# A change to a kernel

A Trainium2 kernel in Tile. Each change is traced through the code before it is run; then its result is given, and at the end why.

## The inputs

From the reference program:

~~~python
D_MODEL = 2048
BATCH = 1
SEQ = 256
DEPTH = 1
CHUNK = 64
Q_BLOCK = 128
HEAD_DIM = 128
N_SB_HEADS = 8
N_DIFF_HEADS = 4
SB_WIDTH = N_SB_HEADS * HEAD_DIM
DIFF_WIDTH = N_DIFF_HEADS * 2 * HEAD_DIM
D_MIX = SB_WIDTH + DIFF_WIDTH
IN_COLS = 3 * SB_WIDTH + 3 * DIFF_WIDTH
ROPE_THETA = 10000.0
N_GROUPS = 4
EXPERTS_PER_GROUP = 8
N_EXPERTS = N_GROUPS * EXPERTS_PER_GROUP
D_EXPERT = 512
TOP_K_INNER = 2
NORM_EPS = 1e-6
NEG_INF = -1e30
kernel_name = "hybrid_stickbreak_diffattn_hmoe"
_drawn_inputs = setup_inputs
def setup_inputs(seed: int = 0) -> dict:
    key = jax.random.key(seed)
    ks = jax.random.split(key, 20)
    f32 = jnp.float32
    nrm = lambda k, shape, sc: (jax.random.normal(k, shape, f32) * sc)
    return {
        "x": nrm(ks[0], (BATCH, SEQ, D_MODEL), 1.0),
        "attn_norm_gain": 1.0 + nrm(ks[1], (DEPTH, D_MODEL), 0.02),
        "w_in": nrm(ks[2], (DEPTH, D_MODEL, IN_COLS), D_MODEL ** -0.5),
        "sb_norm_gain": 1.0 + nrm(ks[3], (DEPTH, HEAD_DIM), 0.02),
        "diff_lambda_q1": nrm(ks[4], (DEPTH, HEAD_DIM), 0.1),
        "diff_lambda_k1": nrm(ks[5], (DEPTH, HEAD_DIM), 0.1),
        "diff_lambda_q2": nrm(ks[6], (DEPTH, HEAD_DIM), 0.1),
        "diff_lambda_k2": nrm(ks[7], (DEPTH, HEAD_DIM), 0.1),
        "diff_subln_gain": 1.0 + nrm(ks[8], (DEPTH, 2 * HEAD_DIM), 0.02),
        "w_out": nrm(ks[9], (DEPTH, D_MIX, D_MODEL), D_MIX ** -0.5),
        "ffn_norm_gain": 1.0 + nrm(ks[10], (DEPTH, D_MODEL), 0.02),
        "w_group_router": nrm(ks[11], (DEPTH, D_MODEL, N_GROUPS), D_MODEL ** -0.5),
        "b_group_router": nrm(ks[12], (DEPTH, N_GROUPS), 0.01),
        "w_expert_router": nrm(ks[13], (DEPTH, D_MODEL, N_EXPERTS), D_MODEL ** -0.5),
        "b_expert_router": nrm(ks[14], (DEPTH, N_EXPERTS), 0.01),
        "w_gate": nrm(ks[15], (DEPTH, N_EXPERTS, D_MODEL, D_EXPERT), D_MODEL ** -0.5),
        "w_up": nrm(ks[16], (DEPTH, N_EXPERTS, D_MODEL, D_EXPERT), D_MODEL ** -0.5),
        "w_down": nrm(ks[17], (DEPTH, N_EXPERTS, D_EXPERT, D_MODEL), D_EXPERT ** -0.5),
        "final_norm_gain": 1.0 + nrm(ks[18], (D_MODEL,), 0.02),
    }
def setup_inputs(seed=0):
    import zlib
    import numpy as np
    out = dict(_drawn_inputs(seed))
    spreads = {}
    factors = {'diff_lambda_q1': 3.294,
     'diff_subln_gain': 10.604,
     'b_group_router': 14.504,
     'b_expert_router': 22.578,
     'final_norm_gain': 8.046,
     'sb_norm_gain': 6.074,
     'ffn_norm_gain': 4.51}
    for name, (base, spread) in spreads.items():
        noise = np.random.default_rng([zlib.crc32(name.encode()), seed]).standard_normal(out[name].shape)
        drawn = base * np.exp(spread * noise) if base else spread * noise
        out[name] = __import__('jax').numpy.asarray(drawn.astype(out[name].dtype))
    for name, factor in factors.items():
        out[name] = (out[name] * factor).astype(out[name].dtype)
    return out
~~~

## The kernel

This version passes the check below. Parts that the changes do not touch are left out, as marked.

~~~python
import math
from collections import deque
from contextlib import ExitStack
import numpy as np
import concourse.bacc as bacc
import concourse.bass as bass
import concourse.tile as tile
from concourse import mybir
from concourse._compat import with_exitstack
from concourse.bass import ds
from concourse.bass_utils import run_bass_kernel_spmd
F32 = mybir.dt.float32
F32R = mybir.dt.float32r
BF = mybir.dt.bfloat16
I32 = mybir.dt.int32
AF = mybir.ActivationFunctionType
OP = mybir.AluOpType
AX = mybir.AxisListType
PSUM = bass.MemoryType.PSUM
P = 128
T = 256
D = 2048
KC = D // P
NB = 4
HD = 128
NSB, NDF = 8, 4
NG, EG, NE = 4, 8, 32
F = 512
C = 64
NA, NBR, NCR = 8, 4, 7
EPS = 1e-6
NEG = -1e30
LAM_INIT = 0.8 - 0.6 * math.exp(-0.3 * 0)
CHUNK = 64
def _layout(*cols):
    at, lo = {}, 0
    for n, w in cols:
        at[n] = (lo, lo + w)
        lo += w
    return at, lo
# ... lines 41 to 44 left out
def _constants():
    cs = [np.zeros((P, w), np.float32) for w in (_W1, _W2, _W3, _W4)]
    def put(name, a):
        for c, at in zip(cs, (_C1, _C2, _C3, _C4)):
            if name in at:
                c[:, at[name][0]:at[name][1]] = np.asarray(a, np.float32)
# ... lines 51 to 55 left out
    put("wt4", np.broadcast_to(np.tile(np.arange(NG, 0, -1), 2), (P, 2 * NG)))
# ... lines 57 to 62 left out
    put("cos", np.tile(np.cos(ang).T, (2, 1)))
    put("sin", np.tile(np.sin(ang).T, (2, 1)))
    return cs
@with_exitstack
def block_kernel(ctx: ExitStack, tc: tile.TileContext, a: dict, out: bass.AP):
    nc = tc.nc
    sync, act, dve, pe, pool = nc.sync, nc.scalar, nc.vector, nc.tensor, nc.gpsimd
    scale = 1.0 / math.sqrt(HD)
    con = ctx.enter_context(tc.tile_pool(name="con", bufs=1))
    ring_a = ctx.enter_context(tc.tile_pool(name="ring_a", bufs=NA))
    def slot(pl):
        return pl.tile([P, 2048], F32, tag="slot", name="slot")
    s_attn = ExitStack()
    s_p1 = ExitStack()
    xt = s_p1.enter_context(tc.tile_pool(name="xt", bufs=1))
    wsp = s_p1.enter_context(tc.tile_pool(name="wsp", bufs=3))
    acc_ps = s_p1.enter_context(tc.tile_pool(name="acc_ps", bufs=4, space=PSUM))
    at = s_attn.enter_context(tc.tile_pool(name="at", bufs=2))
    at_ps = s_attn.enter_context(tc.tile_pool(name="at_ps", bufs=4, space=PSUM))
    smallp = con.tile([P, 2 * KC + 3], F32, name="smallp")
    act.dma_start(smallp, a["gains"])
    ga, gsb, gdf = smallp[:, :KC], smallp[:, KC:KC + 1], smallp[:, KC + 1:KC + 3]
    gfp = smallp[:, KC + 3:]
    c1 = con.tile([P, _W1], F32, name="c1")
    c2 = at.tile([P, _W2], F32, name="c2", bufs=1)
    x2 = con.tile([P, 2, D], F32, name="x2")
    rbias = con.tile([P, NG + NE], F32, name="rbias")
    g32 = con.tile([32, 64], F32, name="g32")
    def K(name):
        lo, hi = _C1[name] if name in _C1 else _C2[name]
        return (c1 if name in _C1 else c2)[:, lo:hi]
    ident = K("ident")
    xTf = [slot(ring_a).rearrange("p (k t) -> p k t", k=8) for _ in range(2)]
    xh = xt.tile([P, KC, T], F32R, tag="th", name="xh")
    xl = xt.tile([P, KC, T], F32R, tag="tl", name="xl")
    def load_x(k0, k1):
        xs = xTf[k0 // 8][:, k0 % 8:k0 % 8 + k1 - k0]
        sync.dma_start(xs, a["xT"][:, k0:k1])
        for i in range(k1 - k0):
            c = k0 + i
            act.activation(xh[:, c], xs[:, i], AF.Copy, scale=ga[:, c:c + 1])
            dve.scalar_tensor_tensor(xl[:, c], xs[:, i], ga[:, c:c + 1], xh[:, c].bitcast(F32),
                                     op0=OP.mult, op1=OP.subtract)
    half_c = con.tile([P, 8], F32, name="half_c")
    pool.memset(half_c, -0.5)
    def rstd_of(dst, ss, n):
        dve.tensor_scalar(dst, ss, 1.0 / n, EPS, op0=OP.mult, op1=OP.add)
        pool.tensor_tensor(dst, dst, half_c[:, :dst.shape[1]], op=OP.pow)
    def ps4():
        return at_ps.tile([P, 512], F32, tag="ps", name="ps")
    rs1 = con.tile([P, 2], F32, name="rs1")
    rsb = at.tile([P, T], F32, name="rsb", bufs=1)
    cosr = at.tile([P, T], F32, name="cosr", bufs=1)
    sinr = at.tile([P, 2, T], F32, name="sinr", bufs=1)
    nlam = con.tile([P, 1], F32, name="nlam")
    ss1 = con.tile([P, 2], F32, name="ss1")
# ... lines 119 to 132 left out
    def x_loads():
        sync.dma_start(x2, a["x"].rearrange("(t p) d -> p t d", p=P))
        sync.dma_start(c1, a["consts1"])
    def more_loads():
# ... lines 137 to 150 left out
        lsum = con.tile([P, 2], F32, name="lsum")
# ... lines 152 to 154 left out
        lexp = con.tile([P, 2], F32, name="lexp")
# ... lines 156 to 158 left out
    def gain_rows(dst, ps, b):
        for i in range(8):
            pe.matmul(ps[:, i * 64:(i + 1) * 64], ident[:32, 8 * b + i:8 * b + i + 1].to_broadcast([32, P]),
                      g32, start=True, stop=True)
        act.activation(dst, ps, AF.Copy)
    bg = deque()
    def step():
        while bg:
            try:
                next(bg[0])
                return
            except StopIteration:
                bg.popleft()
    def stream(w, col, use, before=lambda u: None, split=False):
        for u in range(4):
            before(u)
            w_s = slot(ring_a)
            first = w is a["w_in"] and col == 0
            n = 2 if first and u == 0 else 1
            for i in range(n):
                k0, k1 = 4 * i // n, 4 * (i + 1) // n
                if first:
                    load_x(4 * u + k0, 4 * u + k1)
                sync.dma_start(w_s.rearrange("p (k n) -> p k n", k=4)[:, k0:k1],
                               w[u * 512 + k0 * P:u * 512 + k1 * P, col:col + 512]
                               .rearrange("(k p) n -> p k n", p=P))
            for hf in range(2):
                wh = wsp.tile([P, 2, 512], F32R, name="wh")
                wl = wsp.tile([P, 2, 512], F32R, name="wl")
                src = w_s[:, hf * 1024:(hf + 1) * 1024].rearrange("p (k n) -> p k n", k=2)
                if split:
                    v = src.rearrange("p k (a m h d) -> p (k a) m h d", a=2, m=2, h=2)
                    o = [z.rearrange("p k (a h m d) -> p (k a) h m d", a=2, m=2, h=2) for z in (wh, wl)]
                    for h in range(2):
                        act.activation(o[0][:, :, h], v[:, :, :, h], AF.Copy)
                        dve.tensor_sub(o[1][:, :, h], v[:, :, :, h], o[0][:, :, h].bitcast(F32))
                else:
                    act.activation(wh, src, AF.Copy)
                    dve.tensor_sub(wl, src, wh.bitcast(F32))
                for j in range(2):
                    use(4 * u + 2 * hf + j, wh[:, j], wl[:, j])
                step()
    def acc2():
        return [acc_ps.tile([P, 512], F32, tag="acc", name="acc") for _ in range(2)]
    def project(w, col, lh, ll, before=lambda u: None):
        accs = acc2()
        def use(k, wh, wl):
            for t in range(2):
                tt = slice(t * P, (t + 1) * P)
                pe.matmul(accs[t], lh[:, k, tt], wh, start=k == 0, stop=False)
                pe.matmul(accs[t], lh[:, k, tt], wl, start=False, stop=False)
                pe.matmul(accs[t], ll[:, k, tt], wh, start=False, stop=k == KC - 1)
        stream(w, col, use, before)
        return accs
    def project_T(col, split, before=lambda u: None):
        accs = acc2()
        def use(k, wh, wl):
            for i in range(4):
                o = accs[i // 2][:, (i % 2) * T:(i % 2 + 1) * T]
                bh, bl = (z[:, i * P:(i + 1) * P] for z in (wh, wl))
                pe.matmul(o, bh, xh[:, k], start=k == 0 and i % 2 == 0, stop=False, skip_group_check=True)
                pe.matmul(o, bl, xh[:, k], start=False, stop=False, skip_group_check=True)
                pe.matmul(o, bh, xl[:, k], start=False, stop=k == KC - 1 and i % 2 == 1,
                          skip_group_check=True)
        stream(a["w_in"], col, use, before, split)
        return [p.rearrange("p (i t) -> p i t", i=2) for p in accs]
    def rows(col):
        accs = project(a["w_in"], col, xh, xl)
        r = at.tile([P, 2, 512], F32, name="v")
        act.activation(r[:, 0], accs[0], AF.Copy, scale=rs1[:, 0:1])
        dve.tensor_scalar_mul(r[:, 1], accs[1], rs1[:, 1:2])
        return r
    def bcr(v):
        return v[:, None, :].to_broadcast([P, 2, T])
    def cols_T(accs, name):
        r = at.tile([P, 4, T], F32, name=name, bufs=2 if name == "q" else 1)
        for b in range(2):
            dve.tensor_tensor(r[:, 2 * b:2 * b + 2], accs[b], bcr(rsb), op=OP.mult)
        return r
    def rope_T(accs, name):
        r = at.tile([P, 4, T], F32, name=name, bufs=2 if name == "q" else 1)
        for b in range(2):
            o = r[:, 2 * b:2 * b + 2]
            s = at.tile([P, 2, T], F32, name="rope", bufs=1)
            dve.tensor_tensor(o, accs[b], bcr(cosr), op=OP.mult)
            for h in range(2):
                dve.tensor_tensor(s[:, h], accs[b][:, 1 - h], sinr[:, h], op=OP.mult)
            dve.tensor_add(o, o, s)
        return r.rearrange("p (a h) t -> p a h t", a=2)
    mixT = at.tile([P, KC, T], F32, name="mixT", bufs=1)
    def add_mask(p, mask):
        diag = p[:, :3 * P].rearrange("p (a b) -> p a b", a=3)[:, 0:3:2]
        dve.tensor_tensor(diag, diag, mask[:, None, :].to_broadcast([P, 2, P]), op=OP.add)
    def a_T(av):
        p = ps4()
        for i in range(3):
            pe.transpose(p[:, i * P:(i + 1) * P], av[:, i * P:(i + 1) * P], ident)
        s = at.tile([P, 3, P], F32, name="aT")
        dve.tensor_copy(s.rearrange("p a b -> p (a b)"), p[:, :3 * P])
        return s
    def normed(po, n, width):
        o = at.tile([P, n, width], F32, name="o")
        act.activation(o.rearrange("p a b -> p (a b)"), po, AF.Copy)
        sq = at.tile([P, n, width], F32, name="sq", bufs=1)
        dve.tensor_tensor(sq, o, o, op=OP.mult)
        rs = at.tile([P, n], F32, name="rs")
        dve.tensor_reduce(rs, sq, axis=AX.X, op=OP.add)
        rstd_of(rs, rs, width)
        dve.tensor_tensor(o, o, rs[:, :, None].to_broadcast([P, n, width]), op=OP.mult)
        return o
    def sb_scores(q, k, c):
        p = ps4()
        pe.matmul(p[:, :P], q[:, c, :P], k[:, c, :P], start=True, stop=True)
        pe.matmul(p[:, P:3 * P], q[:, c, P:], k[:, c], start=True, stop=True)
        add_mask(p, K("mstrict"))
        sg = at.tile([P, 3 * P], F32, name="sg")
        kp = at.tile([P, 3 * P], F32, name="kp")
        act.activation(kp, p[:, :3 * P], AF.Sigmoid, scale=-scale)
        act.activation(sg, p[:, :3 * P], AF.Sigmoid, scale=scale)
        r = at.tile([P, 3 * P + 1], F32, name="r")
        dve.memset(r[:, 3 * P:], 1.0)
        for lo, hi in ((0, P), (P, 3 * P)):
            rv = kp[:, lo:hi][:, ::-1]
            dve.tensor_tensor_scan(r[:, lo:hi][:, ::-1], rv, rv, 1.0, op0=OP.mult, op1=OP.bypass)
        dve.tensor_tensor(sg, sg, r[:, 1:], op=OP.mult)
        return sg
    def sb_values(po, aT, v, c, hh):
        vc = slice(c * HD, (c + 1) * HD)
        o0 = po[:, (2 * hh) * P:(2 * hh + 1) * P]
        o1 = po[:, (2 * hh + 1) * P:(2 * hh + 2) * P]
        pe.matmul(o0, aT[:, 0], v[:, 0, vc], start=True, stop=True)
        pe.matmul(o1, aT[:, 1], v[:, 0, vc], start=True, stop=False)
        pe.matmul(o1, aT[:, 2], v[:, 1, vc], start=False, stop=True)
# ... lines 292 to 298 left out
        po = ps4()
# ... lines 300 to 306 left out
        pt = ps4()
# ... lines 308 to 310 left out
    def df_scores(q, k, hl):
# ... lines 312 to 320 left out
        for m in range(2):
            p = ps[m]
            add_mask(p, K("mchunk"))
            mx = at.tile([P, 2], F32, name="mx")
# ... lines 325 to 327 left out
            e = at.tile([P, 3 * P], F32, name="sg" if m == 0 else "kp")
            sm = at.tile([P, 2], F32, name="sm%d" % m)
# ... lines 330 to 343 left out
    def df_probs(q, k, aTs):
        a0 = df_scores(q, k, 0)
        yield
        a1 = df_scores(q, k, 1)
        yield
        yield
        aTs.append(a_T(a0))
        yield
        aTs.append(a_T(a1))
    def df_values(aT, v, hl):
        po = ps4()
        vc = slice(hl * 256, hl * 256 + 256)
        pe.matmul(po[:, :256], aT[:, 0], v[:, 0, vc], start=True, stop=True)
        pe.matmul(po[:, 256:], aT[:, 1], v[:, 0, vc], start=True, stop=False)
        pe.matmul(po[:, 256:], aT[:, 2], v[:, 1, vc], start=False, stop=True)
        return normed(po, 2, 256)
    def df_mix(o, h):
        pt = ps4()
        for f in range(2):
            for t in range(2):
                i = 2 * f + t
                pe.transpose(pt[:, i * P:(i + 1) * P], o[:, t, f * P:(f + 1) * P], ident)
        for f in range(2):
            dve.tensor_scalar(mixT[:, NSB + 2 * h + f], pt[:, f * 256:(f + 1) * 256],
                              gdf[:, f:f + 1], 1.0 - LAM_INIT, op0=OP.mult, op1=OP.mult)
    def df_out(aTs, v, h):
        o0 = df_values(aTs[0], v, 0)
        yield
        o1 = df_values(aTs[1], v, 1)
        yield
        df_mix(o0, h)
        yield
        df_mix(o1, h + 1)
    def drain():
        while bg:
            step()
    for g in range(2):
        c0 = g * 512
        if g == 0:
            qa = project_T(c0, False)
            norms = row_norms()
            more = more_loads()
            def before(u):
                if u == 2:
                    x_loads()
                    next(more)
                    next(norms)
                if u == 3:
                    next(norms, None)
                    next(more, None)
# ... lines 394 to 414 left out
    mh = xt.tile([P, KC, T], F32R, tag="th", name="mh")
    ml = xt.tile([P, KC, T], F32R, tag="tl", name="ml")
    def mix_split(c):
        act.activation(mh[:, c:c + 2], mixT[:, c:c + 2], AF.Copy)
        dve.tensor_sub(ml[:, c:c + 2], mixT[:, c:c + 2], mh[:, c:c + 2].bitcast(F32))
    def out_before(u):
        if u < 2:
            for c in range(6 * u, 6 * u + 6, 2):
                mix_split(c)
        elif u == 3:
            drain()
            mix_split(12)
            mix_split(14)
    first_out = project(a["w_out"], 0, mh, ml, out_before)
    s_attn.close()
    s_rt = ExitStack()
    hpl = ctx.enter_context(tc.tile_pool(name="hpl", bufs=1, reuse_waits="tile", side="right"))
    ring_b = ctx.enter_context(tc.tile_pool(name="ring_b", bufs=NBR, reuse_waits="tile", side="right"))
    rt = s_rt.enter_context(tc.tile_pool(name="rt", bufs=1, reuse_waits="tile"))
    rt_ps = s_rt.enter_context(tc.tile_pool(name="rt_ps", bufs=1, space=PSUM, reuse_waits="tile"))
    hp_ = hpl.tile([P, 2, KC, P], F32, name="hp")
    wr = rt.tile([P, KC, NG + NE], F32, name="wr")
    c4 = rt.tile([P, _W4], F32, name="c4")
# ... lines 438 to 440 left out
    ss2 = con.tile([P, 2, NB], F32, name="ss2")
    lg = [rt_ps.tile([P, NG + NE], F32, name="lg%d" % t) for t in range(2)]
    def pt2():
        return rt_ps.tile([P, 512], F32, tag="pt", name="pt", bufs=2)
    def logits(b, accs):
        gf = rt.tile([P, 512], F32, name="gf", bufs=2)
        sync.dma_start(gf, a["ffn_gain"][:, b * 512:(b + 1) * 512].to_broadcast([P, 512]))
        yield
        hT = rt.tile([P, 2, 4, P], F32, name="hrT")
        for t in range(2):
            xb = x2[:, t, b * 512:(b + 1) * 512]
            dve.tensor_tensor(xb, xb, accs[t], op=OP.add)
            sq = rt.tile([P, 512], F32, name="sq2")
            act.activation(sq, xb, AF.Square, accum_out=ss2[:, t, b:b + 1])
        yield
        for t in range(2):
            pt = pt2()
            for i in range(4):
                pe.transpose(pt[:, i * P:(i + 1) * P], x2[:, t, b * 512 + i:(b + 1) * 512:4], ident)
            act.activation(hT[:, t].rearrange("p a b -> p (a b)"), pt, AF.Copy)
        for t in range(2):
            dve.tensor_tensor(hp_[:, t, 4 * b:4 * b + 4],
                              x2[:, t, b * 512:(b + 1) * 512].rearrange("p (q k) -> p k q", k=4),
                              gf.rearrange("p (q k) -> p k q", k=4), op=OP.mult)
        yield
        for t in range(2):
            for i in range(4):
                c = 4 * b + i
                pe.matmul(lg[t], hT[:, t, i], wr[:, c], start=c == 0, stop=c == KC - 1)
    for b in range(NB):
        lgen = logits(b, first_out) if not b else None
        if b:
            acc_next = []
            lgen = logits(b, acc_next)
            next(lgen)
            acc_next += project(a["w_out"], b * 512, mh, ml)
        else:
            next(lgen)
        bg.append(lgen)
    drain()
    rst = con.tile([P, 2], F32, name="rst")
    sst = con.tile([P, 2], F32, name="sst")
    dve.tensor_reduce(sst, ss2, axis=AX.X, op=OP.add)
    rstd_of(rst, sst, D)
    def small(name, *shape, dt=F32, pl=rt):
        return pl.tile([P] + list(shape), dt, name=name)
    def bc(v, n):
        return v[:, :, None].to_broadcast([P, v.shape[1], n])
    LG = small("LG", 2, NG)
    LE = small("LE", 2, NE)
    for t in range(2):
        dve.scalar_tensor_tensor(LG[:, t], lg[t][:, :NG], rst[:, t:t + 1], rbias[:, :NG], op0=OP.mult, op1=OP.add)
        dve.scalar_tensor_tensor(LE[:, t], lg[t][:, NG:], rst[:, t:t + 1], rbias[:, NG:], op0=OP.mult, op1=OP.add)
# ... lines 494 to 496 left out
    dve.tensor_reduce(em, e8, axis=AX.X, op=OP.max)
    dve.tensor_reduce(gm, LG, axis=AX.X, op=OP.max)
    ex = small("ex", 2 * NG, EG)
    ge = small("ge", 2, NG)
    dve.tensor_tensor(ex, e8, bc(em, EG), op=OP.subtract)
    dve.tensor_tensor(ge, LG, bc(gm, NG), op=OP.subtract)
    act.activation(ex, ex, AF.Exp)
    key = small("key", 2, NG)
    dve.tensor_tensor(key, LG, bc(gm, NG), op=OP.is_ge)
    dve.tensor_tensor(key, key, c4[:, P:].rearrange("p (t n) -> p t n", t=2), op=OP.mult)
    km = small("km", 2)
    dve.tensor_reduce(km, key, axis=AX.X, op=OP.max)
    oh = small("oh", 2, NG)
    dve.tensor_tensor(oh, key, bc(km, NG), op=OP.is_equal)
    es = small("es", 2 * NG)
    dve.tensor_reduce(es, ex, axis=AX.X, op=OP.add)
# ... lines 513 to 529 left out
    M = small("M", 2, NE, dt=BF)
# ... lines 531 to 548 left out
        dve.tensor_reduce(gs, ge, axis=AX.X, op=OP.add)
        gv = small("gv", 2)
        dve.tensor_reduce(gv, ge, axis=AX.X, op=OP.max)
# ... lines 552 to 564 left out
    S0 = con.tile([P, 2, P], F32, name="S0")
# ... lines 566 to 572 left out
    ring_c = ctx.enter_context(tc.tile_pool(name="ring_c", bufs=NCR, reuse_waits="tile"))
    wk = ctx.enter_context(tc.tile_pool(name="wk", bufs=1, reuse_waits="tile"))
    m_ps = ctx.enter_context(tc.tile_pool(name="m_ps", bufs=2, space=PSUM, reuse_waits="tile"))
    gu_ps = ctx.enter_context(tc.tile_pool(name="gu_ps", bufs=1, space=PSUM, reuse_waits="tile"))
    y_ps = ctx.enter_context(tc.tile_pool(name="y_ps", bufs=4, space=PSUM, reuse_waits="tile"))
    order = [ring_b] * NBR + [ring_a] * NA + [ring_c] * NCR
    units = [0]
    def next_slot():
        units[0] += 1
        return slot(order[(units[0] - 1) % len(order)])
    def unit(src, view=lambda s: s):
        s = next_slot()
        sync.dma_start(view(s), src)
        return s
    def ps_m():
        return m_ps.tile([P, 512], F32, tag="m", name="m")
    def gather_mat(sels):
        S = wk.tile([P, 2, P], F32, name="S")
        for lo, io, rcol, _ in sels:
            for t in range(2):
                dve.tensor_scalar(S[:, t, lo:lo + io.shape[1]], io, rcol(t), rst[:, t:t + 1],
                                  op0=OP.is_equal, op1=OP.mult)
        return S
    def scatter_mat(sels, fill=None):
        cS = wk.tile([P, 2, P], F32, name="cS")
        for lo, io, rcol, wcol in sels:
            for t in range(2):
                dve.tensor_scalar(cS[:, t, lo:lo + io.shape[1]], io, rcol(t), wcol(t),
                                  op0=OP.is_equal, op1=OP.mult)
        if fill:
            dve.memset(cS[:, :, fill:], 0.0)
        p = ps_m()
        for t in range(2):
            pe.transpose(p[:, t * P:(t + 1) * P], cS[:, t], ident)
        cT = wk.tile([P, 2, P], F32, name="cT", bufs=2)
        act.activation(cT.rearrange("p a b -> p (a b)"), p[:, :2 * P], AF.Copy)
        return cT
    def gather(S, b):
        hT = wk.tile([P, 4, P], F32, name="hT", bufs=4)
        p = ps_m()
        for i in range(4):
            for t in range(2):
                pe.matmul(p[:, i * P:(i + 1) * P], hp_[:, t, 4 * b + i], S[:, t], start=t == 0, stop=t == 1)
        d = hT.rearrange("p a b -> p (a b)")
        if b % 2:
            act.activation(d, p, AF.Copy)
        else:
            dve.tensor_copy(d, p)
        return hT
    def hidden_T(pg, pu):
        sg = wk.tile([P, F], F32, tag="row", name="sg", bufs=2)
        act.activation(sg, pg, AF.Silu)
        dve.tensor_tensor(sg, sg, pu, op=OP.mult)
        p = ps_m()
        for i in range(4):
            pe.transpose(p[:, i * P:(i + 1) * P], sg[:, i * P:(i + 1) * P], ident)
        hid = wk.tile([P, 4, P], F32, name="hid")
        act.activation(hid.rearrange("p a b -> p (a b)"), p, AF.Copy)
        return hid
    def scatter(cT, py, nb, n0=0, n1=512):
        Y = wk.tile([P, 512], F32, tag="row", name="Y", bufs=2)
        act.activation(Y[:, n0:n1], py[:, n0:n1], AF.Copy)
        for t in range(2):
            p = ps_m()
            pe.matmul(p[:, n0:n1], cT[:, t], Y[:, n0:n1], start=True, stop=True)
            xb = x2[:, t, nb * 512 + n0:nb * 512 + n1]
            dve.tensor_tensor(xb, xb, p[:, n0:n1], op=OP.add)
    def gate_up(ps, lhs, w, e, b):
        ws = [unit(w[e + i, b * 512:(b + 1) * 512].rearrange("(p k) f -> p (k f)", k=4)) for i in range(2)]
        for kk in range(4):
            for i in range(2):
                pe.matmul(ps[C * i:C * i + C], lhs[:, kk, C * i:C * i + C], ws[i][:, kk * F:(kk + 1) * F],
                          start=b == 0 and kk == 0, stop=b == 3 and kk == 3)
    fss = wk.tile([P, 2, 2 * NB], F32, name="fss")
    frs = wk.tile([P, 2], F32, name="frs")
    gfin = [None]
    fo = [None, None]
    def final_gain(b):
        gain_rows(gfin[0][:, b * 512:(b + 1) * 512], ps_m(), b)
    def final_block(n0, n1, i):
        for t in range(2):
            s = slice(n0, n1)
            act.activation(fo[t][:, s], x2[:, t, s], AF.Square, accum_out=fss[:, t, i:i + 1])
            dve.tensor_tensor(fo[t][:, s], x2[:, t, s], gfin[0][:, s], op=OP.mult)
    def final_store(n):
        dve.tensor_reduce(frs, fss[:, :, :n], axis=AX.X, op=OP.add)
        rstd_of(frs, frs, D)
        for t in range(2):
            for h in range(2):
                s = slice(h * 1024, (h + 1) * 1024)
                if t == 1 and h == 0:
                    act.activation(fo[t][:, s], fo[t][:, s], AF.Copy, scale=frs[:, t:t + 1])
                else:
                    dve.tensor_scalar_mul(fo[t][:, s], fo[t][:, s], frs[:, t:t + 1])
                sync.dma_start(out[t * P:(t + 1) * P, s], fo[t][:, s])
    def sels_of(e):
        return [(C * i, K("iota")[:, :C], lambda t, i=i: r1[:, t, e + i:e + i + 1],
                 lambda t, i=i: cw[:, t, e + i:e + i + 1]) for i in range(2)]
    hT = [None] * 4
    done = []
    for e in range(0, NE, 2):
        last = e == NE - 2
        pg = gu_ps.tile([P, F], F32, name="pg")
        pu = gu_ps.tile([P, F], F32, name="pu")
        for b in range(4):
            if not e:
                hT[b] = gather(S0, b)
            gate_up(pg, hT[b], a["w_gate"], e, b)
            if done:
                scatter(done[0], done[1][b], b)
        cT = scatter_mat(sels_of(e))
        if last:
            gfin[0] = next_slot()
        for b in range(4):
            gate_up(pu, hT[b], a["w_up"], e, b)
            if last:
                final_gain(b)
        S = None if last else gather_mat(sels_of(e + 2))
        hid = hidden_T(pg, pu)
        py = [y_ps.tile([P, 512], F32, tag="y", name="y") for _ in range(NB)]
        if not last:
            for k in range(4):
                ws = [unit(a["w_down"][e + i, k * P:(k + 1) * P]) for i in range(2)]
                for nb in range(NB):
                    for i in range(2):
                        pe.matmul(py[nb][C * i:C * i + C], hid[:, k, C * i:C * i + C],
                                  ws[i][:, nb * 512:(nb + 1) * 512], start=k == 0, stop=k == 3)
                hT[k] = gather(S, k)
            done = [cT, py]
            continue
        cuts = ((0, 512), (512, 1024), (1024, 1536), (1536, 1792), (1792, 2048))
        wds = [[unit(a["w_down"][e + i, :, n0:n1].rearrange("(k p) n -> p k n", p=P),
                     lambda s: s[:, :4 * (n1 - n0)].rearrange("p (k n) -> p k n", k=4)) for i in range(2)]
               for n0, n1 in cuts]
        fo[0], fo[1] = next_slot(), next_slot()
        for j, (n0, n1) in enumerate(cuts):
# ... lines 709 to 714 left out
            scatter(cT, py[nb], nb, o, o + n)
            final_block(n0, n1, j)
    final_store(5)
    n_max = nc.values_load(nmax_i[0:1, 0:1], min_val=0, max_val=T)
    with tc.If(n_max > C):
        cnt = wk.tile([P, 1], F32, name="cnt")
        dve.memset(cnt, 0.0)
        with tc.For_i(0, NE, 1) as ev:
            sel = wk.tile([P, NE], F32, name="sel")
            dve.tensor_scalar(sel, K("eiota"), cnt, None, op0=OP.is_equal)
            rc = wk.tile([P, 2], F32, name="rc")
            wc = wk.tile([P, 2], F32, name="wc")
            sc = wk.tile([P, NE], F32, name="sc")
# ... lines 728 to 733 left out
            for sh, n in ((C, P), (P, T - C - P)):
                dve.tensor_scalar_add(rc, rc, -float(sh))
                sels = [(0, K("iota")[:, :n], lambda t: rc[:, t:t + 1], lambda t: wc[:, t:t + 1])]
                S = gather_mat(sels)
                if n < P:
                    dve.memset(S[:, :, n:], 0.0)
                cT = scatter_mat(sels, n if n < P else None)
                pg = gu_ps.tile([P, F], F32, name="pg")
                pu = gu_ps.tile([P, F], F32, name="pu")
# ... lines 743 to 752 left out
                py = [y_ps.tile([P, 512], F32, tag="y", name="y") for _ in range(NB)]
# ... lines 754 to 762 left out
        gfin[0], fo[0], fo[1] = (slot(ring_a) for _ in range(3))
# ... lines 764 to 768 left out
    def c(a):
        return np.ascontiguousarray(a)
# ... lines 771 to 800 left out
def kernel(**inputs):
    arrays = _arrays(inputs)
    nc = bacc.Bacc("TRN2", target_bir_lowering=False, num_devices=1)
    aps = {n: nc.dram_tensor("in_" + n, v.shape, mybir.dt.from_np(v.dtype), kind="ExternalInput").ap()
           for n, v in arrays.items()}
    out = nc.dram_tensor("out_0_dram", (T, D), F32, kind="ExternalOutput").ap()
    with tile.TileContext(nc) as tc:
        block_kernel(tc, aps, out)
    r = run_bass_kernel_spmd(nc, [{"in_" + n: v for n, v in arrays.items()}], core_ids=[0])
    return r.results[0]["out_0_dram"].reshape(1, T, D)
~~~

## The check

Each version is built for the chip and then run in the instruction-level simulator with its race detector on. The run must end, and the outputs must be finite and agree with the reference within bounds. A version can fail by a data race, a semaphore race, a deadlock, NaN or inf, wrong values, a read of memory that it has not written, or a refusal by the build. The simulator fills memory that was never written with NaN and refuses most reads of bytes that still belong to an earlier tile. Tile gives a tile its slot at its first write; tiles of one tag take their slots in the order in which the code first writes them, while other ready work may be reordered; a deadlock over slots is found when the kernel is built. The race detector takes semaphore waits and drains, with what follows from them, as order. Queue order serves between TensorE's matmuls and transposes, except in the row-tile case below; on another engine it does not order a compute instruction's write after an earlier compute instruction's read, whatever the distance. It also counts as data races, when nothing orders them, two engines on one PSUM bank and 32-partition quadrant, reads included; two matmuls from different row tiles of one tiling mode into one bank and quadrant; and two Pool instructions in which different Q7 cores both read or both write the same 16 partitions, the cores being counted from each operand's start partition. A wait on an engine's compute instruction covers its earlier compute instructions. Most reads of SBUF or PSUM bytes last written under another tensor's name are refused, padding included.

## Change 1, to the kernel above

~~~diff
--- before.py
+++ after.py
@@ -27,7 +27,7 @@
 NG, EG, NE = 4, 8, 32
 F = 512
 C = 64
-NA, NBR, NCR = 8, 4, 7
+NA, NBR, NCR = 8, 5, 6
 EPS = 1e-6
 NEG = -1e30
 LAM_INIT = 0.8 - 0.6 * math.exp(-0.3 * 0)
@@ -93,15 +93,21 @@
         return (c1 if name in _C1 else c2)[:, lo:hi]
     ident = K("ident")
     xTf = [slot(ring_a).rearrange("p (k t) -> p k t", k=8) for _ in range(2)]
-    xh = xt.tile([P, KC, T], F32R, tag="th", name="xh")
-    xl = xt.tile([P, KC, T], F32R, tag="tl", name="xl")
+    def quarters(name):
+        h, l = [], []
+        for i in range(4):
+            h.append(xt.tile([P, 4, T], F32R, tag="h%d" % i, name=name + "h"))
+            l.append(xt.tile([P, 4, T], F32R, tag="l%d" % i, name=name + "l"))
+        return h, l
+    xh, xl = quarters("x")
     def load_x(k0, k1):
         xs = xTf[k0 // 8][:, k0 % 8:k0 % 8 + k1 - k0]
         sync.dma_start(xs, a["xT"][:, k0:k1])
         for i in range(k1 - k0):
             c = k0 + i
-            act.activation(xh[:, c], xs[:, i], AF.Copy, scale=ga[:, c:c + 1])
-            dve.scalar_tensor_tensor(xl[:, c], xs[:, i], ga[:, c:c + 1], xh[:, c].bitcast(F32),
+            h, l = xh[c // 4][:, c % 4], xl[c // 4][:, c % 4]
+            act.activation(h, xs[:, i], AF.Copy, scale=ga[:, c:c + 1])
+            dve.scalar_tensor_tensor(l, xs[:, i], ga[:, c:c + 1], h.bitcast(F32),
                                      op0=OP.mult, op1=OP.subtract)
     half_c = con.tile([P, 8], F32, name="half_c")
     pool.memset(half_c, -0.5)
@@ -169,61 +175,61 @@
                 return
             except StopIteration:
                 bg.popleft()
-    def stream(w, col, use, before=lambda u: None, split=False):
+    def unit_parts(w, u, col, split=False, pieces=1, ahead=lambda k0, k1: None):
+        w_s = slot(ring_a)
+        for i in range(pieces):
+            k0, k1 = 4 * i // pieces, 4 * (i + 1) // pieces
+            ahead(4 * u + k0, 4 * u + k1)
+            sync.dma_start(w_s.rearrange("p (k n) -> p k n", k=4)[:, k0:k1],
+                           w[u * 512 + k0 * P:u * 512 + k1 * P, col:col + 512]
+                           .rearrange("(k p) n -> p k n", p=P))
+        for hf in range(2):
+            wh = wsp.tile([P, 2, 512], F32R, name="wh")
+            wl = wsp.tile([P, 2, 512], F32R, name="wl")
+            src = w_s[:, hf * 1024:(hf + 1) * 1024].rearrange("p (k n) -> p k n", k=2)
+            if split:
+                v = src.rearrange("p k (a m h d) -> p (k a) m h d", a=2, m=2, h=2)
+                o = [z.rearrange("p k (a h m d) -> p (k a) h m d", a=2, m=2, h=2) for z in (wh, wl)]
+                for h in range(2):
+                    act.activation(o[0][:, :, h], v[:, :, :, h], AF.Copy)
+                    dve.tensor_sub(o[1][:, :, h], v[:, :, :, h], o[0][:, :, h].bitcast(F32))
+            else:
+                act.activation(wh, src, AF.Copy)
+                dve.tensor_sub(wl, src, wh.bitcast(F32))
+            yield hf, wh, wl
+    def stream(col, use, before, split=False):
         for u in range(4):
             before(u)
-            w_s = slot(ring_a)
-            first = w is a["w_in"] and col == 0
-            n = 2 if first and u == 0 else 1
-            for i in range(n):
-                k0, k1 = 4 * i // n, 4 * (i + 1) // n
-                if first:
-                    load_x(4 * u + k0, 4 * u + k1)
-                sync.dma_start(w_s.rearrange("p (k n) -> p k n", k=4)[:, k0:k1],
-                               w[u * 512 + k0 * P:u * 512 + k1 * P, col:col + 512]
-                               .rearrange("(k p) n -> p k n", p=P))
-            for hf in range(2):
-                wh = wsp.tile([P, 2, 512], F32R, name="wh")
-                wl = wsp.tile([P, 2, 512], F32R, name="wl")
-                src = w_s[:, hf * 1024:(hf + 1) * 1024].rearrange("p (k n) -> p k n", k=2)
-                if split:
-                    v = src.rearrange("p k (a m h d) -> p (k a) m h d", a=2, m=2, h=2)
-                    o = [z.rearrange("p k (a h m d) -> p (k a) h m d", a=2, m=2, h=2) for z in (wh, wl)]
-                    for h in range(2):
-                        act.activation(o[0][:, :, h], v[:, :, :, h], AF.Copy)
-                        dve.tensor_sub(o[1][:, :, h], v[:, :, :, h], o[0][:, :, h].bitcast(F32))
-                else:
-                    act.activation(wh, src, AF.Copy)
-                    dve.tensor_sub(wl, src, wh.bitcast(F32))
+            first = {"pieces": 1 + (u == 0), "ahead": load_x} if col == 0 else {}
+            for hf, wh, wl in unit_parts(a["w_in"], u, col, split, **first):
                 for j in range(2):
                     use(4 * u + 2 * hf + j, wh[:, j], wl[:, j])
                 step()
     def acc2():
         return [acc_ps.tile([P, 512], F32, tag="acc", name="acc") for _ in range(2)]
-    def project(w, col, lh, ll, before=lambda u: None):
-        accs = acc2()
-        def use(k, wh, wl):
-            for t in range(2):
-                tt = slice(t * P, (t + 1) * P)
-                pe.matmul(accs[t], lh[:, k, tt], wh, start=k == 0, stop=False)
-                pe.matmul(accs[t], lh[:, k, tt], wl, start=False, stop=False)
-                pe.matmul(accs[t], ll[:, k, tt], wh, start=False, stop=k == KC - 1)
-        stream(w, col, use, before)
-        return accs
+    def rows3(accs, lh, ll, wh, wl, start, stop, tiles=(0, 1)):
+        for t in tiles:
+            tt = slice(t * P, (t + 1) * P)
+            pe.matmul(accs[t], lh[:, tt], wh, start=start, stop=False)
+            pe.matmul(accs[t], lh[:, tt], wl, start=False, stop=False)
+            pe.matmul(accs[t], ll[:, tt], wh, start=False, stop=stop)
     def project_T(col, split, before=lambda u: None):
         accs = acc2()
         def use(k, wh, wl):
             for i in range(4):
                 o = accs[i // 2][:, (i % 2) * T:(i % 2 + 1) * T]
                 bh, bl = (z[:, i * P:(i + 1) * P] for z in (wh, wl))
-                pe.matmul(o, bh, xh[:, k], start=k == 0 and i % 2 == 0, stop=False, skip_group_check=True)
-                pe.matmul(o, bl, xh[:, k], start=False, stop=False, skip_group_check=True)
-                pe.matmul(o, bh, xl[:, k], start=False, stop=k == KC - 1 and i % 2 == 1,
+                h, l = xh[k // 4][:, k % 4], xl[k // 4][:, k % 4]
+                pe.matmul(o, bh, h, start=k == 0 and i % 2 == 0, stop=False, skip_group_check=True)
+                pe.matmul(o, bl, h, start=False, stop=False, skip_group_check=True)
+                pe.matmul(o, bh, l, start=False, stop=k == KC - 1 and i % 2 == 1,
                           skip_group_check=True)
-        stream(a["w_in"], col, use, before, split)
+        stream(col, use, before, split)
         return [p.rearrange("p (i t) -> p i t", i=2) for p in accs]
-    def rows(col):
-        accs = project(a["w_in"], col, xh, xl)
+    def rows(col, before=lambda u: None):
+        accs = acc2()
+        stream(col, lambda k, wh, wl: rows3(accs, xh[k // 4][:, k % 4], xl[k // 4][:, k % 4], wh, wl,
+                                            k == 0, k == KC - 1), before)
         r = at.tile([P, 2, 512], F32, name="v")
         act.activation(r[:, 0], accs[0], AF.Copy, scale=rs1[:, 0:1])
         dve.tensor_scalar_mul(r[:, 1], accs[1], rs1[:, 1:2])
@@ -258,13 +264,13 @@
         return s
     def normed(po, n, width):
         o = at.tile([P, n, width], F32, name="o")
-        act.activation(o.rearrange("p a b -> p (a b)"), po, AF.Copy)
-        sq = at.tile([P, n, width], F32, name="sq", bufs=1)
-        dve.tensor_tensor(sq, o, o, op=OP.mult)
+        sq = at.tile([P, width], BF, name="sq", bufs=1)
         rs = at.tile([P, n], F32, name="rs")
-        dve.tensor_reduce(rs, sq, axis=AX.X, op=OP.add)
+        p3 = po.rearrange("p (a b) -> p a b", a=n)
+        for i in range(n):
+            act.activation(sq, p3[:, i], AF.Square, accum_out=rs[:, i:i + 1])
         rstd_of(rs, rs, width)
-        dve.tensor_tensor(o, o, rs[:, :, None].to_broadcast([P, n, width]), op=OP.mult)
+        dve.tensor_tensor(o, p3, rs[:, :, None].to_broadcast([P, n, width]), op=OP.mult)
         return o
     def sb_scores(q, k, c):
         p = ps4()
@@ -412,21 +418,36 @@
         v = rows(c0 + 2048)
         drain()
         bg.append(df_out(aTs, v, 2 * g))
-    mh = xt.tile([P, KC, T], F32R, tag="th", name="mh")
-    ml = xt.tile([P, KC, T], F32R, tag="tl", name="ml")
-    def mix_split(c):
-        act.activation(mh[:, c:c + 2], mixT[:, c:c + 2], AF.Copy)
-        dve.tensor_sub(ml[:, c:c + 2], mixT[:, c:c + 2], mh[:, c:c + 2].bitcast(F32))
-    def out_before(u):
-        if u < 2:
-            for c in range(6 * u, 6 * u + 6, 2):
-                mix_split(c)
-        elif u == 3:
-            drain()
-            mix_split(12)
-            mix_split(14)
-    first_out = project(a["w_out"], 0, mh, ml, out_before)
-    s_attn.close()
+    mh, ml = quarters("m")
+    def mix_split(q):
+        for c in range(0, 4, 2):
+            src = mixT[:, 4 * q + c:4 * q + c + 2]
+            act.activation(mh[q][:, c:c + 2], src, AF.Copy)
+            dve.tensor_sub(ml[q][:, c:c + 2], src, mh[q][:, c:c + 2].bitcast(F32))
+    def out_part(q, b, tick=(step, step)):
+        accs = acc2()
+        for hf, wh, wl in unit_parts(a["w_out"], q, b * 512):
+            for j in range(2):
+                c = 2 * hf + j
+                rows3(accs, mh[q][:, c], ml[q][:, c], wh[:, j], wl[:, j], c == 0, c == 3)
+            tick[hf]()
+        return accs
+    def add_part(b, accs):
+        for t in range(2):
+            xb = x2[:, t, b * 512:(b + 1) * 512]
+            dve.tensor_tensor(xb, xb, accs[t], op=OP.add)
+    mix_split(0)
+    for q in range(3):
+        for b in range(NB):
+            add_part(b, out_part(q, b))
+            if b == 1:
+                if q == 1:
+                    drain()
+                    mix_split(3)
+                if q < 2:
+                    mix_split(q + 1)
+        if q == 1:
+            s_attn.close()
     s_rt = ExitStack()
     hpl = ctx.enter_context(tc.tile_pool(name="hpl", bufs=1, reuse_waits="tile", side="right"))
     ring_b = ctx.enter_context(tc.tile_pool(name="ring_b", bufs=NBR, reuse_waits="tile", side="right"))
@@ -439,45 +460,62 @@
     sync.dma_start(c4, a["consts4"])
     dve.tensor_tensor(wr, wr, gfp[:, :, None].to_broadcast([P, KC, NG + NE]), op=OP.mult)
     ss2 = con.tile([P, 2, NB], F32, name="ss2")
-    lg = [rt_ps.tile([P, NG + NE], F32, name="lg%d" % t) for t in range(2)]
+    lg = rt_ps.tile([P, 2, NG + NE], F32, name="lg")
     def pt2():
         return rt_ps.tile([P, 512], F32, tag="pt", name="pt", bufs=2)
-    def logits(b, accs):
-        gf = rt.tile([P, 512], F32, name="gf", bufs=2)
+    hTs = {}
+    def norm_T(b, t):
+        sq = rt.tile([P, 512], BF, name="sq2")
+        act.activation(sq, x2[:, t, b * 512:(b + 1) * 512], AF.Square, accum_out=ss2[:, t, b:b + 1])
+        pt = pt2()
+        for i in range(4):
+            pe.transpose(pt[:, i * P:(i + 1) * P], x2[:, t, b * 512 + i:(b + 1) * 512:4], ident)
+        hT = rt.tile([P, 4, P], F32, name="hrT", bufs=2)
+        act.activation(hT.rearrange("p a b -> p (a b)"), pt, AF.Copy)
+        hTs[b, t] = hT
+    def logits(b, t):
+        for i in range(4):
+            c = 4 * b + i
+            pe.matmul(lg[:, t], hTs[b, t][:, i], wr[:, c], start=c == 0 and t == 0, stop=c == KC - 1 and t == 1,
+                      skip_group_check=True)
+    def gained(b):
+        gf = rt.tile([P, 512], F32, name="gf")
         sync.dma_start(gf, a["ffn_gain"][:, b * 512:(b + 1) * 512].to_broadcast([P, 512]))
-        yield
-        hT = rt.tile([P, 2, 4, P], F32, name="hrT")
-        for t in range(2):
-            xb = x2[:, t, b * 512:(b + 1) * 512]
-            dve.tensor_tensor(xb, xb, accs[t], op=OP.add)
-            sq = rt.tile([P, 512], F32, name="sq2")
-            act.activation(sq, xb, AF.Square, accum_out=ss2[:, t, b:b + 1])
-        yield
-        for t in range(2):
-            pt = pt2()
-            for i in range(4):
-                pe.transpose(pt[:, i * P:(i + 1) * P], x2[:, t, b * 512 + i:(b + 1) * 512:4], ident)
-            act.activation(hT[:, t].rearrange("p a b -> p (a b)"), pt, AF.Copy)
         for t in range(2):
             dve.tensor_tensor(hp_[:, t, 4 * b:4 * b + 4],
                               x2[:, t, b * 512:(b + 1) * 512].rearrange("p (q k) -> p k q", k=4),
                               gf.rearrange("p (q k) -> p k q", k=4), op=OP.mult)
-        yield
-        for t in range(2):
-            for i in range(4):
-                c = 4 * b + i
-                pe.matmul(lg[t], hT[:, t, i], wr[:, c], start=c == 0, stop=c == KC - 1)
-    for b in range(NB):
-        lgen = logits(b, first_out) if not b else None
+    def tick0(b):
+        if b > 1:
+            logits(b - 2, 0)
+            logits(b - 2, 1)
+            gained(b - 2)
+    def tick1(b):
         if b:
-            acc_next = []
-            lgen = logits(b, acc_next)
-            next(lgen)
-            acc_next += project(a["w_out"], b * 512, mh, ml)
-        else:
-            next(lgen)
-        bg.append(lgen)
-    drain()
+            norm_T(b - 1, 0)
+            norm_T(b - 1, 1)
+    for b in range(NB - 1):
+        add_part(b, out_part(3, b, (lambda: tick0(b), lambda: tick1(b))))
+    accs = acc2()
+    parts = list(unit_parts(a["w_out"], 3, (NB - 1) * 512))
+    for t in range(2):
+        for hf, wh, wl in parts:
+            for j in range(2):
+                c = 2 * hf + j
+                rows3(accs, mh[3][:, c], ml[3][:, c], wh[:, j], wl[:, j], c == 0, c == 3, (t,))
+            if t == 0:
+                (tick0, tick1)[hf](NB - 1)
+            elif hf == 0:
+                logits(NB - 2, 0)
+                logits(NB - 2, 1)
+        xb = x2[:, t, (NB - 1) * 512:]
+        dve.tensor_tensor(xb, xb, accs[t], op=OP.add)
+    norm_T(NB - 1, 0)
+    norm_T(NB - 1, 1)
+    logits(NB - 1, 0)
+    logits(NB - 1, 1)
+    gained(NB - 2)
+    gained(NB - 1)
     rst = con.tile([P, 2], F32, name="rst")
     sst = con.tile([P, 2], F32, name="sst")
     dve.tensor_reduce(sst, ss2, axis=AX.X, op=OP.add)
@@ -488,9 +526,9 @@
         return v[:, :, None].to_broadcast([P, v.shape[1], n])
     LG = small("LG", 2, NG)
     LE = small("LE", 2, NE)
-    for t in range(2):
-        dve.scalar_tensor_tensor(LG[:, t], lg[t][:, :NG], rst[:, t:t + 1], rbias[:, :NG], op0=OP.mult, op1=OP.add)
-        dve.scalar_tensor_tensor(LE[:, t], lg[t][:, NG:], rst[:, t:t + 1], rbias[:, NG:], op0=OP.mult, op1=OP.add)
+    for L, n0, n1 in ((LG, 0, NG), (LE, NG, NG + NE)):
+        dve.tensor_tensor(L, lg[:, :, n0:n1], bc(rst, n1 - n0), op=OP.mult)
+        dve.tensor_tensor(L, L, rbias[:, None, n0:n1].to_broadcast([P, 2, n1 - n0]), op=OP.add)
     e8 = LE.rearrange("p t (g e) -> p (t g) e", g=NG)
     em = small("em", 2 * NG)
     gm = small("gm", 2)
@@ -575,7 +613,7 @@
     m_ps = ctx.enter_context(tc.tile_pool(name="m_ps", bufs=2, space=PSUM, reuse_waits="tile"))
     gu_ps = ctx.enter_context(tc.tile_pool(name="gu_ps", bufs=1, space=PSUM, reuse_waits="tile"))
     y_ps = ctx.enter_context(tc.tile_pool(name="y_ps", bufs=4, space=PSUM, reuse_waits="tile"))
-    order = [ring_b] * NBR + [ring_a] * NA + [ring_c] * NCR
+    order = [ring_b] * NBR + [ring_c] * 2 + [ring_a] * 4 + [ring_c] + [ring_a] * (NA - 4) + [ring_c] * (NCR - 3)
     units = [0]
     def next_slot():
         units[0] += 1
@@ -587,14 +625,14 @@
     def ps_m():
         return m_ps.tile([P, 512], F32, tag="m", name="m")
     def gather_mat(sels):
-        S = wk.tile([P, 2, P], F32, name="S")
+        S = wk.tile([P, 2, P], F32, tag="oh", name="S")
         for lo, io, rcol, _ in sels:
             for t in range(2):
                 dve.tensor_scalar(S[:, t, lo:lo + io.shape[1]], io, rcol(t), rst[:, t:t + 1],
                                   op0=OP.is_equal, op1=OP.mult)
         return S
     def scatter_mat(sels, fill=None):
-        cS = wk.tile([P, 2, P], F32, name="cS")
+        cS = wk.tile([P, 2, P], F32, tag="oh", name="cS")
         for lo, io, rcol, wcol in sels:
             for t in range(2):
                 dve.tensor_scalar(cS[:, t, lo:lo + io.shape[1]], io, rcol(t), wcol(t),
@@ -626,7 +664,7 @@
         p = ps_m()
         for i in range(4):
             pe.transpose(p[:, i * P:(i + 1) * P], sg[:, i * P:(i + 1) * P], ident)
-        hid = wk.tile([P, 4, P], F32, name="hid")
+        hid = wk.tile([P, 4, P], F32, name="hid", bufs=2)
         act.activation(hid.rearrange("p a b -> p (a b)"), p, AF.Copy)
         return hid
     def scatter(cT, py, nb, n0=0, n1=512):
@@ -670,41 +708,51 @@
                  lambda t, i=i: cw[:, t, e + i:e + i + 1]) for i in range(2)]
     hT = [None] * 4
     done = []
-    for e in range(0, NE, 2):
-        last = e == NE - 2
+    def scatter_done(b):
+        if done:
+            scatter(done[0][0], done[0][1][b], b)
+            if b == 3:
+                done.pop(0)
+    def gates(e, gather_first):
         pg = gu_ps.tile([P, F], F32, name="pg")
         pu = gu_ps.tile([P, F], F32, name="pu")
         for b in range(4):
-            if not e:
-                hT[b] = gather(S0, b)
+            if gather_first is not None:
+                hT[b] = gather(gather_first, b)
             gate_up(pg, hT[b], a["w_gate"], e, b)
-            if done:
-                scatter(done[0], done[1][b], b)
+            scatter_done(b)
         cT = scatter_mat(sels_of(e))
-        if last:
-            gfin[0] = next_slot()
         for b in range(4):
             gate_up(pu, hT[b], a["w_up"], e, b)
-            if last:
+            if e == NE - 2:
                 final_gain(b)
-        S = None if last else gather_mat(sels_of(e + 2))
-        hid = hidden_T(pg, pu)
+        return cT, hidden_T(pg, pu)
+    def down(e, cT, hid, S):
         py = [y_ps.tile([P, 512], F32, tag="y", name="y") for _ in range(NB)]
-        if not last:
-            for k in range(4):
-                ws = [unit(a["w_down"][e + i, k * P:(k + 1) * P]) for i in range(2)]
-                for nb in range(NB):
-                    for i in range(2):
-                        pe.matmul(py[nb][C * i:C * i + C], hid[:, k, C * i:C * i + C],
-                                  ws[i][:, nb * 512:(nb + 1) * 512], start=k == 0, stop=k == 3)
+        for k in range(4):
+            ws = [unit(a["w_down"][e + i, k * P:(k + 1) * P]) for i in range(2)]
+            for nb in range(NB):
+                for i in range(2):
+                    pe.matmul(py[nb][C * i:C * i + C], hid[:, k, C * i:C * i + C],
+                              ws[i][:, nb * 512:(nb + 1) * 512], start=k == 0, stop=k == 3)
+            if S is not None:
                 hT[k] = gather(S, k)
-            done = [cT, py]
-            continue
-        cuts = ((0, 512), (512, 1024), (1024, 1536), (1536, 1792), (1792, 2048))
-        wds = [[unit(a["w_down"][e + i, :, n0:n1].rearrange("(k p) n -> p k n", p=P),
-                     lambda s: s[:, :4 * (n1 - n0)].rearrange("p (k n) -> p k n", k=4)) for i in range(2)]
-               for n0, n1 in cuts]
-        fo[0], fo[1] = next_slot(), next_slot()
+        done.append((cT, py))
+    def down_cols(e, cT, hid, cuts, after):
+        py = [y_ps.tile([P, 512], F32, tag="y", name="y") for _ in range(NB)]
+        wds = []
+        for n0, n1 in cuts:
+            n = n1 - n0
+            wds.append([unit(a["w_down"][e + i, :, n0:n1].rearrange("(k p) n -> p k n", p=P),
+                             lambda s: s[:, :4 * n].rearrange("p (k n) -> p k n", k=4)) for i in range(2)])
+        if after:
+            fo[0], fo[1] = next_slot(), next_slot()
+        def finish(j):
+            n0, n1 = cuts[j]
+            nb = n0 // 512
+            scatter(cT, py[nb], nb, n0 - 512 * nb, n1 - 512 * nb)
+            if after:
+                after(n0, n1, j)
         for j, (n0, n1) in enumerate(cuts):
             n, nb = n1 - n0, n0 // 512
             o = n0 - 512 * nb
@@ -712,8 +760,18 @@
                 for i in range(2):
                     pe.matmul(py[nb][C * i:C * i + C, o:o + n], hid[:, k, C * i:C * i + C],
                               wds[j][i][:, k * n:(k + 1) * n], start=k == 0, stop=k == 3)
-            scatter(cT, py[nb], nb, o, o + n)
-            final_block(n0, n1, j)
+            if j:
+                finish(j - 1)
+        finish(len(cuts) - 1)
+    for e in range(0, NE - 4, 2):
+        cT, hid = gates(e, None if e else S0)
+        down(e, cT, hid, gather_mat(sels_of(e + 2)))
+    cT0, hid0 = gates(NE - 4, None)
+    gfin[0] = next_slot()
+    cT, hid = gates(NE - 2, gather_mat(sels_of(NE - 2)))
+    cols = [(i * 512, i * 512 + 512) for i in range(NB)]
+    down_cols(NE - 4, cT0, hid0, cols, None)
+    down_cols(NE - 2, cT, hid, cols[:3] + [(1536, 1792), (1792, 2048)], final_block)
     final_store(5)
     n_max = nc.values_load(nmax_i[0:1, 0:1], min_val=0, max_val=T)
     with tc.If(n_max > C):
@@ -734,10 +792,10 @@
             for sh, n in ((C, P), (P, T - C - P)):
                 dve.tensor_scalar_add(rc, rc, -float(sh))
                 sels = [(0, K("iota")[:, :n], lambda t: rc[:, t:t + 1], lambda t: wc[:, t:t + 1])]
+                cT = scatter_mat(sels, n if n < P else None)
                 S = gather_mat(sels)
                 if n < P:
                     dve.memset(S[:, :, n:], 0.0)
-                cT = scatter_mat(sels, n if n < P else None)
                 pg = gu_ps.tile([P, F], F32, name="pg")
                 pu = gu_ps.tile([P, F], F32, name="pu")
                 hT = [gather(S, b) for b in range(4)]
~~~

### Trace

1. Hunks in order.
- Constants: `NA, NBR, NCR` become 8, 5, 6; slots of 8 KiB per partition.
- `quarters`: xh, xl become eight `xt` tiles [P,4,T], tags h0..h3, l0..l3, one slot each.
- `unit_parts`, `stream`, `rows3`, `project_T`, `rows`: same loads, quarter indexing, `wsp` tags wh, wl (3 slots).
- `normed`: ScalarE Square reads PSUM `po` into bf16 `sq` with `accum_out`; VectorE multiplies from PSUM.
- Output projection: loops over quarter q, then block b; `x2` accumulates; `s_attn.close()` after q == 1.
- Router: `lg` one PSUM tile [P,2,36]; `norm_T`, `logits`, `gained`, ticks; hrT 2 slots, gf 1 slot.
- `order` interleaved; `S` and `cS` share tag "oh" (1 slot); `hid` 2 slots.
- Expert loop split into `gates`, `down`, `down_cols`; last two pairs reordered.
- Overflow loop: `scatter_mat` before `gather_mat`.

2. Quarter tags. `mix_split(0)` writes mh[0] into the slot of xh[0]; all readers of xh are in the last `rows(c0 + 2048)`, issued earlier. The splits run 0, then 1 (q=0, b=1), then 3 and 2 (q=1, b=1). Each precedes `out_part` of its quarter. `mix_split` 0 to 1 read mixT columns 0..7, written by the left-out `sb_pair`. Is mixT 12..15 written before `mix_split(3)`? `drain()` stands directly above it, and by then `df_out(aTs, v, 2)` is finished. Both remaining splits come before `s_attn.close()`, so no `at` tile is read afterwards.

3. `normed`. `sq` is written n times on ScalarE, one tile, never read; Tile tracks that write-after-write. ScalarE and VectorE both read bank `po`; the VectorE read needs `rs`, which follows the last Square through `rstd_of`, so the two are ordered. The multiply has one PSUM input, `p3`, and `rs` is in SBUF: legal. Whether bf16 `sq` lowers the sum: the Trainium skill, ScalarE activation tables, states that the accumulator adds the fp32 results.

4. Output projection. Each `out_part` opens a group with `c == 0` and stops at `c == 3`, two of four `acc` banks; `add_part` reads them before the next pair but one. Each x2 block receives four partial sums, q = 0..3. For q=3, b=3, `parts = list(...)` holds two wh and two wl tiles at once against `bufs=3`: it fits. The lambdas capture `b` and run inside the same trip.

5. `lg` in one bank, 72 fp32 columns. Does a second start wipe the first group? `start=c == 0 and t == 0` fires once, at `logits(0, 0)`, issued first in `tick0(2)`. The Trainium skill, PSUM, gives this idiom: one first matmul per bank and quadrant, later groups on disjoint columns overwrite where bits are clear. Columns 0..35 and 36..71 are disjoint, so `logits(0, 1)` overwrites at c=0 and then adds.

6. hrT slots. `tick1(1)` writes (0,0), (0,1); `tick0(2)` reads them; `tick1(2)` writes (1,*); `tick0(3)` reads; `tick1(3)` writes (2,*); t=1, hf=0 reads; then `norm_T(3, *)` and `logits(3, *)`. Readers always precede the next writers. `norm_T(b-1)` follows `add_part(b-1)`; `gained` runs for 0, 1, 2, 3 once each. All eight `ss2` columns are written before the reduce.

7. Tag "oh". `gates(e)`: cS written, transposed, released. `gather_mat(e+2)` writes S; `down` gathers it four times; the next cS follows. In `gates(30)`, S is read in the first loop, before `scatter_mat`. In the overflow loop cS is consumed before S is written, which the swap secures. The gathers in `gates(30)` reuse hT slots whose last readers are the up matmuls of pair 28, already issued.

8. cT, hid, py. cT(26) is freed by the scatters in `gates(28)`; cT(28) and cT(30) fill 2 slots. hid0 and hid fill 2. In `gates(30)` `done` is empty, since `down(26)` was popped at b=3 of `gates(28)`. In the second `down_cols`, cuts 3 and 4 share `py[3]`: the start of cut 4 comes before `finish(3)` reads columns 0..255. The start clears bits only and writes columns 256..511; the data stay readable, and Tile serialises the two engines on the bank.

9. Ring order, 19 positions: 0-4 b; 5, 6 c; 7-10 a; 11 c; 12-15 a; 16-18 c. That gives 5 b, 8 a, 6 c, matching the pools. A pair uses 24 units; 14 pairs give indices 0..335. `gates(28)` takes 336..351, `gfin[0]` 352 (position 10, ring_a), `gates(30)` 353..368, first `down_cols` 369..376, second 377..386, `fo` 387, 388.

10. Slots are given at first write, and `gfin[0]` is first written by `final_gain(0)`, after units 361, 362. It lives until the last `final_block`. ring_a tiles after it in write order: 364, 365, 366, 367 (positions 3..6 are b, b, c, c, so these four are not ring_a; corrected next).

11. Positions are index minus 342 from 342 to 360, minus 361 from 361 to 379, minus 380 after. 361..365 are b, 366, 367 c, 368..371 a, 372 c, 373..376 a, 377..379 c, 380..384 b, 385, 386 c, 387, 388 a. ring_a tiles written after gfin: 368, 369, 370, 371, 373, 374, 375, 376, 387, 388. If slots come from a free pool, gfin holds one of eight and seven remain. Unit 376 is the eighth; 368 is released by the up matmuls at b=3, which need only earlier loads, so 376 gets a slot. `fo[0]`, `fo[1]` need two of 369..376, released by the first `down_cols`. No cycle, given allocation from the free pool as Tile's scheduler does it. ring_c has 377, 378, 379, 385, 386 live with 372 freed: at most 6. ring_b has 380..384: 5.

12. Does gfin's late write block a load? Units 354..357 (ring_a) are written before it; their readers are gate matmuls ahead on TensorE. `final_gain(0)` then finds a slot. `g32` is filled in left-out lines; not judged.

13. Space. Before the `s_rt` close (left out), ring_b grows by 8 KiB; `rt` shrinks by 2 KiB (gf) and 1 KiB (sq2), hrT stays 4 KiB: net +5 KiB, while `at` is closed, which held mixT 16 KiB, q, v and more. In the expert phase the rings total 19 slots as before; "oh" saves 1 KiB, hid adds 2 KiB: net +1 KiB. The total depends on `_W1` and left-out tiles, so it cannot be formed. PSUM: `rt_ps` falls from 4 banks to 3.

14. LG, LE: one PSUM input each, broadcasts [P,2,n] match; (lg·rst)+bias is unchanged.

15. No printed line leads to a fault. The riskiest new accesses are the single-start `lg` bank, closed by `start=c == 0 and t == 0`, and the long-lived `gfin[0]` in ring_a, closed by the slot count of step 11. Residual risks are the +1 KiB in the expert phase and slot order in ring_a. The forecast is a pass.

Verdict before the run: it passes the check (chance of passing: 66 in 100).

### Result

The version passed the check.

## Why change 1 passed

A near version deadlocked:

~~~text
DeadlockException: Deadlock detected!
Tile cS_8243 (needed by I-8244, InstTensorScalarPtr from kernel.py::615) is waiting for a slot of tag 'oh' of pool 'wk' (bufs=1); all of that tag's slots are held by S_8240.
Tile slot_8359 (needed by I-8360, InstDMACopy from kernel.py::783) is waiting for a slot of tag 'slot' (without tag= or offset=, a tile's tag is its name) of pool 'ring_a' (bufs=8); all of that tag's slots are held by slot_8297, slot_8303, slot_8309, slot_8315, slot_8321, slot_8327, slot_8333, slot_8339.
If the tiles on a line above must be live at the same time, raise bufs= for their tag or give some of them another tag.
  line 834, in kernel: with tile.TileContext(nc) as tc:
~~~

From that version to this one (the hunks that bear on the fault; 6 others are left out):

~~~diff
--- before.py
+++ after.py
@@ -762,8 +793,8 @@
                 dve.tensor_scalar_add(rc, rc, -float(sh))
                 sels = [(0, K("iota")[:, :n], lambda t: rc[:, t:t + 1], lambda t: wc[:, t:t + 1])]
+                cT = scatter_mat(sels, n if n < P else None)
                 S = gather_mat(sels)
                 if n < P:
                     dve.memset(S[:, :, n:], 0.0)
-                cT = scatter_mat(sels, n if n < P else None)
                 pg = gu_ps.tile([P, F], F32, name="pg")
                 pu = gu_ps.tile([P, F], F32, name="pu")
~~~

The weakest place was tag "oh". `S` and `cS` now share it, and pool `wk` has `bufs=1`, so one must be released before the other is first written. The rule comes from the message: a tile waits while all slots of its tag are held.

The near version ran the overflow loop in the old order, `S = gather_mat(sels)` and then `cT = scatter_mat(...)`. `S_8240` took the one slot. Its readers, `hT = [gather(S, b) for b in range(4)]`, stand after `scatter_mat`, whose first write to `cS_8243` waited for that slot. The message does not print the closing edge. Likely it is tag "m" of `m_ps`: the tile transposed from `cS` is first written ahead of the gathers' tiles. The `ring_a` line likely follows, with eight weight slots held by matmuls that need those gathers. The build found the cycle, so no program existed.

This version moves `cT = scatter_mat(sels, n if n < P else None)` above `S = gather_mat(sels)`. The transposes of `cS` need nothing from `S`, so the slot is free when `S` is written. The kernel before the change had the old order safely, because `S` and `cS` were separate tags. In the main loop the four gathers of each `S` already precede the next `scatter_mat`. A chip run: not run.

The trace in hindsight. Step 7 decided it: "cS is consumed before S is written, which the swap secures". Step 15 ranked `lg` and `gfin[0]` above it.

Step 10, "ring_a tiles after it in write order: 364, 365, 366, 367", is false, as it noted; they begin at 368. Step 12, "Units 354..357 (ring_a)", is true: they take positions 12 to 15 and are written before `gfin[0]`, and step 11's count holds. Step 2, "all readers of xh are in the last `rows(c0 + 2048)`", is false as worded: `project_T` and the earlier `rows` calls read `xh` too. Only the last readers are there, which is all the step needs.

Steps 2, 12 and 13 rested on left-out lines (`sb_pair`, `g32`, `_W1`). The pass settles the +1 KiB and the `ring_a` slots for the build.

To carry over. When two tiles are merged onto one tag with a single slot, check at every call site, conditional and loop bodies included, that the last reader of the first tile is written before the first write of the second.
